# A change to a kernel

A Trainium2 kernel in Tile for eight cores. Each change is traced through the code before it is run; then its result is given, and at the end why.

## The inputs

From the reference program:

~~~python
D_MODEL = 1024
BATCH = 1
SEQ = 512
DEPTH = 2
CHUNK = 64
EPS = 1e-6
N_EVEN = (DEPTH + 1) // 2
N_ODD = DEPTH // 2
A_WIDTH = 512
A_BLOCKS = 8
A_BLOCK = A_WIDTH // A_BLOCKS
CONV_WIDTH = 4
RG_C = 8.0
B_HEADS = 8
B_HEAD_DIM = 64
B_WIDTH = B_HEADS * B_HEAD_DIM
LEFT_CHUNKS = 8
BAND = LEFT_CHUNKS + 1
REL_CLIP = 256
AB_IN = 2 * A_WIDTH + 3 * B_WIDTH
AB_MIX = A_WIDTH + B_WIDTH
C_HEADS = 8
C_DK = 128
C_DV = 128
C_WIDTH = C_HEADS * C_DK
C_IN = 2 * C_HEADS * C_DK + 2 * C_HEADS * C_DV
N_GROUPS = 4
EXPERTS_PER_GROUP = 8
N_EXPERTS = N_GROUPS * EXPERTS_PER_GROUP
TOP_K = 2
D_EXPERT = 512
MOE_BLOCK = 128
kernel_name = "hybrid_rglru_chunkattn_hgrn2_hmoe"
_drawn_inputs = setup_float32
def setup_float32(seed: int = 0) -> dict:
    key = jax.random.key(0)
    ks = jax.random.split(key, 24)
    def nrm(k, shape, scale):
        return jax.random.normal(k, shape, jnp.float32) * scale
    u = jax.random.uniform(ks[11], (N_EVEN, A_WIDTH), jnp.float32, minval=0.9, maxval=0.999)
    log_a = jnp.log(u) / RG_C
    rg_lambda = log_a - jnp.log(-jnp.expm1(log_a))
    return {
        "x": nrm(ks[0], (BATCH, SEQ, D_MODEL), 1.0),
        "norm_mix_g": 1.0 + nrm(ks[1], (DEPTH, D_MODEL), 0.02),
        "norm_ffn_g": 1.0 + nrm(ks[2], (DEPTH, D_MODEL), 0.02),
        "norm_final_g": 1.0 + nrm(ks[3], (D_MODEL,), 0.02),
        "ab_w_in": nrm(ks[4], (N_EVEN, D_MODEL, AB_IN), D_MODEL ** -0.5),
        "ab_conv_w": nrm(ks[5], (N_EVEN, CONV_WIDTH, A_WIDTH), CONV_WIDTH ** -0.5),
        "ab_conv_b": nrm(ks[6], (N_EVEN, A_WIDTH), 0.01),
        "rg_w_a": nrm(ks[7], (N_EVEN, A_BLOCKS, A_BLOCK, A_BLOCK), A_BLOCK ** -0.5),
        "rg_b_a": nrm(ks[8], (N_EVEN, A_WIDTH), 0.01),
        "rg_w_x": nrm(ks[9], (N_EVEN, A_BLOCKS, A_BLOCK, A_BLOCK), A_BLOCK ** -0.5),
        "rg_b_x": nrm(ks[10], (N_EVEN, A_WIDTH), 0.01),
        "rg_lambda": rg_lambda,
        "attn_rel_bias": nrm(ks[12], (N_EVEN, B_HEADS, 2 * REL_CLIP + 1), 0.1),
        "ab_w_out": nrm(ks[13], (N_EVEN, AB_MIX, D_MODEL), AB_MIX ** -0.5),
        "c_w_in": nrm(ks[14], (N_ODD, D_MODEL, C_IN), D_MODEL ** -0.5),
        "c_lb_logits": nrm(ks[15], (N_ODD + 1, C_WIDTH), 0.5),
        "c_norm_g": 1.0 + nrm(ks[16], (N_ODD, C_HEADS * C_DV), 0.02),
        "c_w_out": nrm(ks[17], (N_ODD, C_HEADS * C_DV, D_MODEL), (C_HEADS * C_DV) ** -0.5),
        "moe_router_group": nrm(ks[18], (DEPTH, D_MODEL, N_GROUPS), D_MODEL ** -0.5),
        "moe_router_expert": nrm(ks[19], (DEPTH, D_MODEL, N_EXPERTS), D_MODEL ** -0.5),
        "moe_w_gate": nrm(ks[20], (DEPTH, N_EXPERTS, D_MODEL, D_EXPERT), D_MODEL ** -0.5),
        "moe_w_up": nrm(ks[21], (DEPTH, N_EXPERTS, D_MODEL, D_EXPERT), D_MODEL ** -0.5),
        "moe_w_down": nrm(ks[22], (DEPTH, N_EXPERTS, D_EXPERT, D_MODEL), D_EXPERT ** -0.5),
    }
def setup_float32(seed=0):
    import zlib
    import numpy as np
    out = dict(_drawn_inputs(seed))
    spreads = {}
    factors = {'norm_final_g': 8.991, 'rg_b_a': 22.563, 'rg_b_x': 5.039, 'c_norm_g': 3.296}
    for name, (base, spread) in spreads.items():
        noise = np.random.default_rng([zlib.crc32(name.encode()), seed]).standard_normal(out[name].shape)
        drawn = base * np.exp(spread * noise) if base else spread * noise
        out[name] = __import__('jax').numpy.asarray(drawn.astype(out[name].dtype))
    for name, factor in factors.items():
        out[name] = (out[name] * factor).astype(out[name].dtype)
    return out
def setup_inputs():
    return {k: jnp.asarray(v).astype(jnp.bfloat16) for k, v in setup_float32(0).items()}
~~~

## The kernel

This version passes the check below. Parts that the changes do not touch are left out, as marked.

~~~python
import contextlib
import ml_dtypes
import numpy as np
import concourse.bass as bass
from concourse import mybir
from concourse.kernels.custom_comms import mesh
BF = mybir.dt.bfloat16
F32 = mybir.dt.float32
FR = mybir.dt.float32r
U8 = mybir.dt.uint8
I32 = mybir.dt.int32
ACT = mybir.ActivationFunctionType
OP = mybir.AluOpType
AX = mybir.AxisListType
G = [list(range(8))]
C8 = ("core_a", "core_b", "hbm")
CAP = 64
EPS = 1e-6
OVERFLOW = False
PACE = (2, 4, 0, 0)
def input_shard_spec():
    return {
# ... lines 23 to 40 left out
def const_table():
    p = np.arange(128)[:, None]
    f = np.arange(128)[None, :]
    ident = (p == f)
    anti = (p + f == 127)
    tri = (p < f)
    iota = np.broadcast_to(np.arange(1, CAP + 1)[None, :], (128, CAP))
    causal = ((p % 32) <= np.arange(32)[None, :])
    return np.ascontiguousarray(np.concatenate([ident, anti, tri, causal, iota], axis=1).astype(ml_dtypes.bfloat16))
def kernel(tc, ins, outs):
    with contextlib.ExitStack() as es:
        Kernel(tc, ins, outs, es).run()
class Kernel:
    def __init__(self, tc, ins, outs, es):
        self.tc, self.nc, self.ins, self.out = tc, tc.nc, ins, outs[0]
        self.cp = es.enter_context(tc.sbuf_pool(name="cp", bufs=1))
        self.wp = es.enter_context(tc.sbuf_pool(name="wp", bufs=4))
        self.ps = es.enter_context(tc.psum_pool(name="ps", bufs=8))
    def bank(self, shape, dt=F32):
        return self.ps.tile(shape, dt, name="bank", tag="bank")
    @contextlib.contextmanager
    def exchange(self, *outs):
        with self.tc.collective(replica_groups=G, shared_outs=list(outs), sems=len(outs)) as cc:
            sems = list(cc.sems)
            def send(dst, src, **pattern):
                sem = sems.pop(0)
                inc = cc.remote_dma_broadcast_einops(dst, src, remote_sem=sem, **(pattern or {"repeat": "R p f -> S p R f"}))
                cc.wait_inc(sem, inc, acquire=[dst])
            yield send
    def table(self, name):
        return self.nc.scalar.preload_act_table_set(name)
    def after(self, inst, gate):
        info = mybir.DependencyInfo(mybir.DependencyClass.Sync, mybir.DependencyReason.DATA)
        self.tc.add_manual_dep(inst.ins, gate.ins.name, info, reason="pace")
    def run(self):
        with self.tc.manual_schedule(engines={mybir.EngineType.Activation}):
            self.body()
    def body(self):
        with self.stage("m0"):
            self.load_early()
            self.prep()
            hT = self.mixer0()
            hT = self.project(0, hT)
        with self.stage("e0"):
            hT = self.moe(0, hT)
        with self.stage("m1"):
            hT = self.mixer1(hT)
            hT = self.project(1, hT)
        with self.stage("e1"):
            self.moe(1, hT)
    @contextlib.contextmanager
    def stage(self, name):
        with self.tc.sbuf_pool(name=name, bufs=1, reuse_waits="tile") as self.sp:
            yield
    def load_early(self):
        nc, ins, cp, sp = self.nc, self.ins, self.cp, self.sp
        self.wif = sp.tile([128, 8, 320], FR, name="wif")
        self.xn = sp.tile([128, 4, 1024], BF, name="xn", tag="xn")
        xv = ins["x"][0].rearrange("(t p) d -> p t d", p=128)
        tab = const_table()
        self.cb = cp.tile([128, tab.shape[1]], BF, name="cb")
        nc.scalar.dma_start(out=self.cb[:], in_=nc.inline_tensor(tab, name="cst_tab")[:, :])
        for t in range(4):
            nc.sync.dma_start(out=self.xn[:, t, :], in_=xv[:, t, :])
        self.rowsA = sp.tile([32, 128], BF, name="rowsA")
        nc.vector.memset(self.rowsA[:], 0.0)
        q = nc.scalar
        q.dma_start(out=self.rowsA[0:8, :], in_=ins["norm_mix_g"][0].rearrange("(k p) -> k p", p=128))
        ext = sp.tile([1, 640], BF, name="ext")
        q.dma_start(out=ext[0:1, 0:384], in_=ins["attn_rel_bias"][0, :, 129:513])
        g = nc.gpsimd
        self.spid = nc.sync.partition_id()
        self.vpid = nc.vector.partition_id()
        self.wi = sp.tile([128, 8, 320], BF, name="wi", tag="wi")
        wv = ins["ab_w_in"][0].rearrange("(k p) c -> p k c", p=128)
        for j in range(5):
            nc.sync.dma_start(out=self.wi[:, :, j * 64:(j + 1) * 64], in_=wv[:, :, bass.ds(self.spid * 64 + j * 512, 64)])
        q.dma_start(out=self.rowsA[8:12, 0:64], in_=ins["ab_conv_w"][0])
        q.dma_start(out=self.rowsA[12:13, 0:64], in_=ins["ab_conv_b"][:, :])
# ... lines 120 to 123 left out
        self.wgb = sp.tile([64, 2, 64], BF, name="wgb")
# ... lines 125 to 127 left out
        extd = nc.dram_tensor("extd", [1, 640], BF)
        g.dma_start(out=extd[:, :], in_=ext[:])
        self.toep = sp.tile([128, 512], BF, name="toep")
        src = extd[0:1, 0:512]
        g.dma_start(out=self.toep[:], in_=bass.AP(src.tensor, src.offset, [[1, 128], [1, 512]]))
        self.rowsB = cp.tile([64, 128], BF, name="rowsB")
# ... lines 134 to 138 left out
        self.wr = cp.tile([128, 2, 36], BF, name="wr")
# ... lines 140 to 144 left out
        self.wo = [cp.tile([128, 8, 128], BF, name="wo%d" % l) for l in range(2)]
        self.wc = cp.tile([128, 8, 512], BF, name="wc")
        self.gfin = cp.tile([128, 128], BF, name="gfin")
# ... lines 148 to 156 left out
    def piece(self, dst, src):
        self.pieces.append((dst, src))
    def expert_pieces(self, l):
        ins, wp = self.ins, self.wp
        for e in range(4):
            wg = wp.tile([128, 8, 512], BF, name="wg")
            wu = wp.tile([128, 8, 512], BF, name="wu")
            wd = wp.tile([128, 4, 1024], BF, name="wd")
            for w, name in ((wg, "moe_w_gate"), (wu, "moe_w_up"), (wd, "moe_w_down")):
                v = ins[name][l, e].rearrange("(k p) f -> p k f", p=128)
                n = v.shape[1] // 2
                for h in range(2):
                    self.piece(w[:, h * n:(h + 1) * n, :], v[:, h * n:(h + 1) * n, :])
            self.wexp.append((wg, wu, wd))
    def fetch(self, n, gate=None):
        for _ in range(min(n, len(self.pieces))):
            dst, src = self.pieces.pop(0)
            d = self.nc.sync.dma_start(out=dst, in_=src)
            if gate is not None:
                self.after(d, gate)
    def prep(self):
        nc, cp, sp = self.nc, self.cp, self.sp
        cb = self.cb
        self.table("natural_log_exp_and_others")
        self.idb, self.anti, self.tri, self.iota = cb[:, 0:128], cb[:, 128:256], cb[:, 256:384], cb[:, 416:416 + CAP]
        self.hGh = [cp.tile([128, 8, 256], BF, name="hGh%d" % h) for h in range(2)]
        self.lgG = [cp.tile([128, 8, 74], F32, name="lgG%d" % h) for h in range(2)]
        self.onesb = cp.tile([128, 128], BF, name="onesb")
        nc.vector.memset(self.onesb[:], 1.0)
        self.eps = cp.tile([128, 1], F32, name="eps")
        nc.vector.memset(self.eps[:], EPS)
        self.idf = cp.tile([128, 128], F32, name="idf")
        nc.gpsimd.tensor_copy(self.idf[:], self.idb)
        self.causal_i = cp.tile([128, 32], I32, name="ci")
        nc.gpsimd.tensor_copy(self.causal_i[:], cb[:, 384:416])
        self.va = sp.tile([128, 32], F32, name="va")
    def prep_gates(self):
        nc, sp, va = self.nc, self.sp, self.va
        t = sp.tile([64, 8], F32, name="lamt")
# ... lines 196 to 212 left out
        self.c8 = sp.tile([64, 2], F32, name="c8")
        v.tensor_scalar(self.c8[:, 0:1], t[:, 6:7], 4.0, None, OP.mult)
        v.tensor_scalar(self.c8[:, 1:2], t[:, 6:7], -4.0, None, OP.mult)
        self.hb = sp.tile([128, 1], F32, name="hb")
        v.tensor_scalar(self.hb[:], va[:, 14:15], 0.5, None, OP.mult)
        self.dconv = sp.tile([64, 4, 2, 64], FR, name="dconv")
        for j in range(4):
            v.tensor_scalar(self.dconv[:, j], self.idf[0:64, 0:64].unsqueeze(1).to_broadcast([64, 2, 64]), va[0:64, 8 + j:9 + j], None, OP.mult)
        self.wgr = sp.tile([64, 128], FR, name="wgr")
        v.tensor_copy(self.wgr[:], self.wgb[:].rearrange("p a b -> p (a b)"))
    def prep_late(self):
        nc, cp = self.nc, self.cp
        pv = self.bank([128, 64], BF)
        nc.tensor.transpose(pv[:], self.rowsB[:], self.idb[0:64, 0:64])
        vec = cp.tile([128, 64], F32, name="vec")
        self.vec = vec
        nc.vector.tensor_copy(vec[:], pv[:])
        self.wrf = cp.tile([128, 2, 36], F32, name="wrf")
        for l in range(2):
            nc.vector.tensor_scalar(self.wrf[:, l, :], self.wr[:, l, :], vec[:, bass.ds(self.vpid + 8 * l, 1)], None, OP.mult)
        lt = cp.tile([128, 8], F32, name="lbt")
        nc.vector.tensor_tensor(lt[:, 0:1], vec[:, 25:26], vec[:, 26:27], OP.subtract)
        nc.scalar.activation(lt[:, 1:2], lt[:, 0:1], ACT.Tanh, scale=0.5)
        nc.vector.tensor_scalar(lt[:, 2:3], lt[:, 1:2], -0.25, 0.25, OP.mult, OP.add)
        nc.vector.tensor_scalar(lt[:, 3:4], lt[:, 1:2], 0.25, 0.75, OP.mult, OP.add)
        nc.vector.tensor_scalar(lt[:, 4:5], lt[:, 2:3], -1.0, None, OP.mult)
        self.fb, self.fa, self.nfb = lt[:, 2:3], lt[:, 3:4], lt[:, 4:5]
    def rstd_of(self, ss, n, name):
        nc = self.nc
        o = self.sp.tile([128, n], F32, name="rstd_" + name)
        nc.scalar.activation(o[:], ss, ACT.Ln, scale=1.0 / 1024, bias=self.eps[:])
        nc.scalar.activation(o[:], o[:], ACT.Exp, scale=-0.5)
        return o
    def warm(self, n):
        pw = self.bank([128, 480])
        for _ in range(n):
            self.nc.tensor.matmul(pw[:], lhsT=self.idb, rhs=self.cb[:, 0:480], start=True, stop=True)
    def bcast_rows(self, rstd):
        nc, sp = self.nc, self.sp
        hl = sp.tile([128, 2, 4], BF, name="rhl")
        nc.vector.tensor_copy(hl[:, 0], rstd[:])
        nc.vector.tensor_tensor(hl[:, 1], rstd[:], hl[:, 0], OP.subtract)
        pb = self.bank([128, 512])
        for t in range(4):
            for j in range(2):
                nc.tensor.matmul(pb[:, t * 128:(t + 1) * 128], lhsT=hl[:, j, t:t + 1].to_broadcast([128, 128]), rhs=self.idb,
                                 start=j == 0, stop=j == 1)
        rb = sp.tile([128, 512], F32, name="rb")
        nc.scalar.copy(rb[:], pb[:])
        return rb
    def mixer0(self):
        nc, sp, va = self.nc, self.sp, self.va
        ss = sp.tile([128, 4], F32, name="ss0")
        junk = sp.tile([128, 1024], BF, name="junk", tag="junk")
        xT = sp.tile([128, 8, 512], FR, name="xT")
        for t in range(4):
            nc.scalar.activation(junk[:], self.xn[:, t, :], ACT.Square, accum_out=ss[:, t:t + 1])
            for h in range(2):
                pt = self.bank([128, 4, 128], BF)
                for k in range(4):
                    kk = h * 4 + k
                    nc.tensor.transpose(pt[:, k, :], self.xn[:, t, kk * 128:(kk + 1) * 128], self.idb)
                o = xT[:, h * 4:h * 4 + 4, t * 128:(t + 1) * 128]
                if h and t:
                    nc.scalar.copy(o, pt[:])
                else:
                    nc.vector.tensor_copy(o, pt[:])
        self.warm(9)
        pv = self.bank([128, 32], BF)
        nc.tensor.transpose(pv[:], self.rowsA[:], self.idb[0:32, 0:32])
        nc.vector.tensor_copy(va[:], pv[:])
        rstd = self.rstd_of(ss[:], 4, "a")
        for k in range(8):
            g = va[:, k:k + 1]
            nc.vector.tensor_scalar(self.wif[:, k, :], self.wi[:, k, :], g, None, OP.mult)
        wi = self.wif
        zA = self.bank([128, 512])
        zB = self.bank([128, 512])
        zV = self.bank([64, 512])
        for k in range(8):
            nc.tensor.matmul(zA[:], lhsT=wi[:, k, 0:128], rhs=xT[:, k, :], start=k == 0, stop=k == 7)
        rb = self.bcast_rows(rstd)
        for k in range(8):
            nc.tensor.matmul(zB[:], lhsT=wi[:, k, 128:256], rhs=xT[:, k, :], start=k == 0, stop=k == 7)
        self.prep_gates()
        self.fetch(16)
        xa = sp.tile([64, 515], FR, name="xa", tag="xa")
        nc.gpsimd.memset(xa[:, 0:3].bitcast(F32), 0.0)
        nc.vector.tensor_tensor(xa[:, 3:515], zA[0:64, :], rb[0:64, :], OP.mult)
        self.table("gelu_apprx_tanh_and_others")
        ga = sp.tile([64, 512], F32, name="ga", tag="ga")
        nc.vector.tensor_tensor(ga[:], zA[64:128, :], rb[64:128, :], OP.mult)
        gel = sp.tile([64, 512], F32, name="gel")
# ... lines 306 to 308 left out
            nc.tensor.matmul(pc[:], lhsT=self.dconv[:, j].rearrange("p a b -> p (a b)"), rhs=xa[:, j:j + 512], start=j == 0, stop=j == 3)
        for k in range(8):
            nc.tensor.matmul(zV[:], lhsT=wi[:, k, 256:320], rhs=xT[:, k, :], start=k == 0, stop=k == 7)
        qT = sp.tile([64, 512], FR, name="qT")
        kT = sp.tile([64, 512], FR, name="kT")
        nc.vector.scalar_tensor_tensor(qT[:], zB[0:64, :], 0.125, rb[0:64, :], OP.mult, OP.mult)
        nc.vector.tensor_tensor(kT[:], zB[64:128, :], rb[64:128, :], OP.mult)
        xc = sp.tile([128, 512], FR, name="xc")
        nc.scalar.activation(xc[:], pc[:], ACT.Identity, bias=va[:, 12:13])
        xcf = xc[:].bitcast(F32)
        pr = self.bank([128, 512])
        nc.tensor.matmul(pr[:], lhsT=self.wgr[:], rhs=xc[0:64, :], start=True, stop=True)
        th = sp.tile([128, 512], F32, name="th")
        nc.scalar.activation(th[:], pr[:], ACT.Tanh, scale=0.5, bias=self.hb[:])
        tt = sp.tile([64, 512], F32, name="ttanh", tag="ttanh")
        nc.scalar.activation(tt[:], th[0:64, :], ACT.Tanh, scale=self.c8[:, 1:2], bias=self.c8[:, 1:2])
        self.prep_late()
        self.table("natural_log_exp_and_others")
        td = sp.tile([128, 128], BF, name="td")
        nc.vector.tensor_copy(td[:], self.toep[:, 0:128])
        nc.vector.memset(td[0:64, 0:64], -1e30)
        vT = sp.tile([64, 512], BF, name="vT")
        nc.vector.tensor_tensor(vT[:], zV[:], rb[0:64, :], OP.mult)
        pvt = self.bank([128, 4, 64], BF)
        for t in range(4):
            nc.tensor.transpose(pvt[:, t, :], vT[:, t * 128:(t + 1) * 128], self.idb[0:64, 0:64])
        v = sp.tile([128, 4, 64], BF, name="v")
        nc.vector.tensor_copy(v[:], pvt[:])
        pSs = []
        for t in range(4):
            L = (t + 1) * 128
            pS = self.bank([128, 512])
            nc.tensor.matmul(pS[:, 0:L], lhsT=qT[:, t * 128:L], rhs=kT[:, 0:L], start=True, stop=False, skip_group_check=True)
            for k in range(t + 1):
                tp = td[:] if k == t else self.toep[:, (t - k) * 128:(t - k + 1) * 128]
                nc.tensor.matmul(pS[:, k * 128:(k + 1) * 128], lhsT=tp, rhs=self.anti, start=False, stop=k == t, skip_group_check=True)
            pSs.append(pS)
        a = sp.tile([64, 512], F32, name="a")
        l1 = sp.tile([64, 512], F32, name="l1")
        l2 = sp.tile([64, 512], F32, name="l2", tag="junk")
        ix = sp.tile([64, 512], F32, name="ix", tag="xa")
        hs = sp.tile([64, 512], F32, name="hs", tag="ga")
        mix = [sp.tile([128, 256], BF, name="mixA%d" % h) for h in range(2)]
        P = sp.tile([128, 4, 512], BF, name="P", tag="wi")
        mx = sp.tile([128, 4, 4], F32, name="mx")
        py = self.bank([128, 512])
        for t in range(4):
            nc.vector.tensor_reduce(mx[:, t, 0:1], pSs[t][:, 0:(t + 1) * 128], AX.X, OP.max, negate=True)
        def exp_of(t):
            L = (t + 1) * 128
            nc.scalar.activation(P[:, t, 0:L], pSs[t][:, 0:L], ACT.Exp, bias=mx[:, t, 0:1], accum_out=mx[:, t, 1:2])
        def attend(t):
            L = (t + 1) * 128
            nc.vector.reciprocal(mx[:, t, 2:3], mx[:, t, 1:2])
            nc.vector.tensor_scalar(P[:, t, 0:L], P[:, t, 0:L], mx[:, t, 2:3], None, OP.mult)
            pT = self.bank([128, 4, 128], BF)
            for k in range(t + 1):
                nc.tensor.transpose(pT[:, k, :], P[:, t, k * 128:(k + 1) * 128], self.idb)
            PT = sp.tile([128, 4, 128], BF, name="PT", bufs=2)
            nc.vector.tensor_copy(PT[:, 0:t + 1, :], pT[:, 0:t + 1, :])
            for k in range(t + 1):
                nc.tensor.matmul(py[64:128, t * 128:L], lhsT=v[:, k, :], rhs=PT[:, k, :], start=k == 0, stop=k == t)
# ... lines 371 to 379 left out
        attend(1)
        nc.vector.scalar_tensor_tensor(ix[:], ix[:], 0.5, l1[:], OP.mult, OP.mult)
        exp_of(2)
        exp_of(3)
        for h in range(2):
            sl = slice(h * 256, h * 256 + 256)
            if h == 0:
                nc.vector.tensor_tensor_scan(hs[:, sl], a[:, sl], ix[:, sl], 0.0, OP.mult, OP.add)
            else:
                nc.vector.tensor_tensor_scan(hs[:, sl], a[:, sl], ix[:, sl], hs[:, 255:256], OP.mult, OP.add)
                attend(2)
                attend(3)
            nc.vector.tensor_tensor(mix[h][0:64, :], hs[:, sl], gel[:, sl], OP.mult)
            nc.scalar.copy(mix[h][64:128, :], py[64:128, sl])
        xres = sp.tile([128, 512], F32, name="xres", tag="ttanh")
        nc.gpsimd.tensor_copy(xres[:].unsqueeze(1), xT[:].bitcast(F32)[:, bass.ds(nc.gpsimd.partition_id(), 1), :])
        return mix, xres
    def project(self, l, arg):
        nc, cp = self.nc, self.cp
        mix, res = arg
        both = self.sp.tile([128, 2, 8, 256], BF, name="mixG", tag="xn")
        mixG = [both[:, h] for h in range(2)]
        hp = self.bank([128, 512])
        hT = cp.tile([128, 512], F32, name="hT%d" % l)
        with self.exchange(*mixG) as send:
            for h in range(2):
                send(mixG[h], mix[h][:])
        for h in range(2):
            sl = slice(h * 256, h * 256 + 256)
            for r in range(8):
                i = nc.tensor.matmul(hp[:, sl], lhsT=self.wo[l][:, r, :], rhs=mixG[h][:, r, :], start=r == 0, stop=r == 7)
                if h == 0 and r == 0:
                    self.fetch(2, i)
            nc.vector.tensor_tensor(hT[:, sl], hp[:, sl], res[:, sl], OP.add)
        return hT
    def moe(self, l, hT):
        nc, tc, cp, sp = self.nc, self.tc, self.cp, self.sp
        last = l == 1
        sq = sp.tile([128, 512], BF, name="sq")
        pn = self.bank([128, 512])
        lgG, hGh, rstd = self.lgG, self.hGh, []
        lt = sp.tile([128, 4, 37], F32, name="lt")
        hn = None
        with self.exchange(lgG[0][:], lgG[1][:], hGh[0][:], hGh[1][:]) as send:
            for h in range(2):
                sl = slice(h * 256, h * 256 + 256)
                lg = self.bank([128, 2, 37])
                nc.scalar.activation(sq[:, sl], hT[:, sl], ACT.Square)
                for t in range(2):
                    s2 = slice(h * 256 + t * 128, h * 256 + t * 128 + 128)
                    nc.tensor.matmul(lg[:, t, 0:36], lhsT=hT[:, s2], rhs=self.wrf[:, l, :], start=True, stop=True)
                    nc.tensor.matmul(lg[:, t, 36:37], lhsT=sq[:, s2], rhs=self.onesb[:, 0:1], start=True, stop=True)
                lgs = sp.tile([128, 74], F32, name="lgs%d" % h)
                nc.vector.tensor_copy(lgs[:], lg[:].rearrange("p t c -> p (t c)"))
                send(lgG[h][:], lgs[:])
                for t in range(2):
                    s2 = slice(h * 256 + t * 128, h * 256 + t * 128 + 128)
                    nc.tensor.transpose(pn[:, s2], hT[:, s2], self.idf[:])
            if last:
                hn = cp.tile([128, 512], F32, name="hn32")
                nc.scalar.copy(hn[:], pn[:])
            for h in range(2):
                nc.vector.tensor_reduce(lt[:, 2 * h:2 * h + 2, :].rearrange("p t c -> p (t c)"), lgG[h][:].rearrange("p r c -> p c r"), AX.X, OP.add)
                rs = self.rstd_of(lt[:, 2 * h:2 * h + 2, 36], 2, "m%d" % h)
                rstd.append(rs)
                hb = sp.tile([128, 2, 128], BF, name="hb%d" % h)
                for t in range(2):
                    nc.scalar.activation(hb[:, t, :], pn[:, h * 256 + t * 128:h * 256 + t * 128 + 128], ACT.Copy, scale=rs[:, t:t + 1])
                send(hGh[h][:], hb[:].rearrange("p t d -> p (t d)"))
        s4 = sp.tile([128, 4, 8], F32, name="s4")
        col = lambda j: s4[:, :, j:j + 1]
        gl = lt[:, :, 0:4]
        nc.vector.tensor_reduce(col(0), gl, AX.X, OP.max)
        g4 = sp.tile([128, 4, 4], F32, name="g4")
        nc.vector.tensor_tensor(g4[:], gl, col(0).to_broadcast([128, 4, 4]), OP.subtract)
        oh = sp.tile([128, 4, 4], F32, name="oh")
        nc.vector.tensor_scalar(oh[:], g4[:], 0.0, -1e30, OP.is_lt, OP.mult)
        el = sp.tile([128, 4, 32], F32, name="el")
        nc.vector.tensor_tensor(el[:].rearrange("p t (g e) -> p t g e", g=4),
                                lt[:, :, 4:36].rearrange("p t (g e) -> p t g e", g=4),
                                oh[:].unsqueeze(3).to_broadcast([128, 4, 4, 8]), OP.add)
        nc.vector.tensor_reduce(col(2), el[:], AX.X, OP.max)
        o1 = sp.tile([128, 4, 32], F32, name="o1")
# ... lines 463 to 466 left out
        o2 = sp.tile([128, 4, 32], F32, name="o2")
        nc.vector.tensor_tensor(o2[:], el[:], col(3).to_broadcast([128, 4, 32]), OP.is_equal)
        mine = bass.ds(self.vpid * 4, 4)
        A = sp.tile([128, 4, 4], BF, name="A")
# ... lines 471 to 475 left out
        pos = sp.tile([128, 4, 4], F32, name="pos")
        i = nc.vector.scalar_tensor_tensor(pos[:], pp[:], 1.0, A[:], OP.add, OP.mult)
        self.fetch(30 if last else 8, i)
        S = self.slots(pos, hGh)
# ... lines 480 to 490 left out
        gt = sp.tile([128, 2, 4, 4], F32, name="gt")
# ... lines 492 to 494 left out
        ghl = sp.tile([128, 4, 2, 4], BF, name="ghl")
        nc.vector.tensor_copy(ghl[:, :, 0, :], gt[:, 0])
        nc.vector.tensor_tensor(ghl[:, :, 1, :], gt[:, 0], ghl[:, :, 0, :], OP.subtract)
        Aall = sp.tile([128, 4, 32], BF, name="Aall")
        nc.vector.tensor_tensor(Aall[:], o1[:], o2[:], OP.add)
        pcnt = self.bank([128, 32])
        for t in range(4):
            nc.tensor.matmul(pcnt[:], lhsT=self.onesb[:], rhs=Aall[:, t, :], start=t == 0, stop=t == 3)
        cnt = sp.tile([128, 1], I32, name="cnt")
        nc.vector.tensor_reduce(cnt[:], pcnt[:], AX.X, OP.max)
        xg = self.dispatch(l, S, hGh)
        gs = self.slot_gates(S, ghl)
        PT = self.slots_T(S, U8)
        PTu = sp.tile([128, 8, 1024], U8, name="PTu")
        PTG = sp.tile([128, 8, 1024], BF, name="PTG")
        YG = [sp.tile([128, 8, 128], BF, name="YG%d" % pr) for pr in range(2)]
        self.table("silu_and_others")
        with self.exchange(PTu[:], YG[0][:], YG[1][:]) as send:
            send(PTu[:], PT[:].rearrange("p s t -> p (s t)"))
            for pr in range(2):
                Y = self.experts(l, pr, xg, gs, pace=True)
                send(YG[pr][:], Y[:], rearrange="R P S F -> S P R F")
                if pr == 0:
                    for r in range(8):
                        if r % 2:
                            nc.scalar.copy(PTG[:, r, :], PTu[:, r, :])
                        else:
                            nc.vector.tensor_copy(PTG[:, r, :], PTu[:, r, :])
        self.table("natural_log_exp_and_others")
        if OVERFLOW:
# ... lines 525 to 531 left out
        if not last:
            po = [self.bank([128, 256]) for _ in range(2)]
            h2 = cp.tile([128, 512], F32, name="h2")
            h16 = cp.tile([128, 512], BF, name="h16")
            for s in range(2):
                for h in range(2):
                    sl = slice(h * 256, h * 256 + 256)
                    for r in range(8):
                        mm = nc.tensor.matmul(po[h][:], lhsT=YG[s][:, r, :], rhs=PTG[:, r, s * 512 + h * 256:s * 512 + h * 256 + 256],
                                         start=s == 0 and r == 0, stop=s == 1 and r == 7)
            self.fetch(1, mm)
            for h in range(2):
                sl = slice(h * 256, h * 256 + 256)
                nc.vector.tensor_tensor(h16[:, sl], po[h][:], hT[:, sl], OP.add)
                nc.vector.tensor_tensor(h2[:, sl], po[h][:], hT[:, sl], OP.add)
            return h2, h16
        po = [self.bank([128, 128]) for _ in range(4)]
        for s in range(2):
            for t in range(4):
                for r in range(8):
                    nc.tensor.matmul(po[t][:], lhsT=PTG[:, r, s * 512 + t * 128:s * 512 + (t + 1) * 128],
                                     rhs=YG[s][:, r, :], start=s == 0 and r == 0, stop=s == 1 and r == 7)
        h3 = sp.tile([128, 4, 128], F32, name="h3")
        pay = [sp.tile([128, 130], F32, name="pay%d" % h) for h in range(2)]
        sq3 = sp.tile([128, 4, 128], F32, name="sq3")
        ob = sp.tile([128, 4, 1024], BF, name="ob")
        ov = self.out[0].rearrange("(t p) d -> p t d", p=128)
        payG = [sp.tile([128, 8, 130], F32, name="payG%d" % h) for h in range(2)]
        with self.exchange(payG[0][:], payG[1][:]) as send:
            for h in range(2):
                t2 = slice(2 * h, 2 * h + 2)
                for t in range(2):
                    nc.vector.tensor_tensor(h3[:, 2 * h + t], po[2 * h + t][:], hn[:, h * 256 + t * 128:h * 256 + t * 128 + 128], OP.add)
                    nc.scalar.activation(sq3[:, 2 * h + t], h3[:, 2 * h + t], ACT.Square, accum_out=pay[h][:, 128 + t:129 + t])
                nc.vector.tensor_tensor(pay[h][:, 0:128].bitcast(BF).rearrange("p (t d) -> p t d", t=2), h3[:, t2],
                                        self.gfin[:].unsqueeze(1).to_broadcast([128, 2, 128]), OP.mult)
                send(payG[h][:], pay[h][:])
        for h in range(2):
            st = sp.tile([128, 2], F32, name="st%d" % h)
# ... lines 571 to 580 left out
    def slots(self, pos, hG):
        nc = self.nc
        P = self.sp.tile([128, 4, 4, CAP], BF, name="Pd")
        for t in range(4):
            nc.vector.tensor_tensor(P[:, t], pos[:, t, :].unsqueeze(2).to_broadcast([128, 4, CAP]),
                                    self.iota.unsqueeze(1).to_broadcast([128, 4, CAP]), OP.is_equal)
        return P
    def dispatch(self, l, P, hGh):
        nc = self.nc
        xg = self.sp.tile([128, 8, 4 * CAP], BF, name="xg")
        for k2 in range(4):
            px = self.bank([128, 2, 4 * CAP])
            for j in range(2):
                k = k2 * 2 + j
                for t in range(4):
                    nc.tensor.matmul(px[:, j, :], lhsT=hGh[t // 2][:, k, (t % 2) * 128:(t % 2) * 128 + 128],
                                     rhs=P[:, t].rearrange("p e s -> p (e s)"), start=t == 0, stop=t == 3)
                g = self.vec[:, 8 * l + k:8 * l + k + 1]
                if j == 0:
                    nc.scalar.activation(xg[:, k, :], px[:, j, :], ACT.Copy, scale=g)
                else:
                    nc.vector.tensor_scalar(xg[:, k, :], px[:, j, :], g, None, OP.mult)
        return xg
    def slot_gates(self, P, ghl):
        nc = self.nc
        gs = self.sp.tile([128, 2, 2, 4], F32, name="gs")
        gc = self.sp.tile([128, 2], F32, name="gc")
        pg = self.bank([128, 2, 8])
        w = 2 * CAP
        for pr in range(2):
            for t in range(4):
                nc.tensor.matmul(pg[0:w, pr, :], lhsT=P[:, t, 2 * pr:2 * pr + 2].rearrange("p e s -> p (e s)"),
                                 rhs=ghl[:, t].rearrange("p a e -> p (a e)"), start=t == 0, stop=t == 3)
        nc.vector.tensor_copy(gs[0:w].rearrange("p r a e -> p (r a e)"), pg[0:w].rearrange("p r c -> p (r c)"))
        for pr in range(2):
            for j in range(2):
                sl = slice(CAP * j, CAP * j + CAP)
                e = 2 * pr + j
                nc.vector.tensor_tensor(gc[sl, pr:pr + 1], gs[sl, pr, 0, e:e + 1], gs[sl, pr, 1, e:e + 1], OP.add)
        return gc
    def slots_T(self, P, dt=BF):
        nc = self.nc
        w = 2 * CAP
        PT = self.sp.tile([128, 2, 512], dt, name="PT%d" % (dt == BF))
        if w < 128:
            nc.vector.memset(PT[:], 0.0)
        for s in range(2):
            pt = self.bank([128, 512], BF)
            for t in range(4):
                nc.tensor.transpose(pt[0:w, t * 128:(t + 1) * 128], P[:, t, 2 * s:2 * s + 2].rearrange("p e s -> p (e s)"), self.idb)
            nc.scalar.copy(PT[0:w, s, :], pt[0:w, :])
        return PT
    def experts(self, l, pr, xg, gc, pace=False):
        nc, sp = self.nc, self.sp
        w = 2 * CAP
        Y = sp.tile([128, 8, 128], BF, name="Y", bufs=2)
# ... lines 637 to 639 left out
        for j in range(2):
# ... lines 641 to 643 left out
            sg = sp.tile([128, 4 * CAP], F32, name="sg", bufs=2)
            he = sp.tile([128, 4, CAP], BF, name="he", bufs=4)
# ... lines 646 to 668 left out
    def overflow(self, l, pos, hGh, ghl, res, last):
        nc, tc, sp = self.nc, self.tc, self.sp
        acc = sp.tile([128, 8, 512], BF, name="acc")
        nc.vector.memset(acc[:], 0.0)
        with tc.For_i(0, 512 // CAP - 1):
            nc.vector.tensor_scalar(pos[:], pos[:], float(-CAP), None, OP.add)
            P = self.slots(pos, hGh)
            xg = self.dispatch(l, P, hGh)
            gc = self.slot_gates(P, ghl)
            PT = self.slots_T(P)
# ... lines 679 to 684 left out
        accG = sp.tile([128, 8, 512], BF, name="accG")
# ... lines 686 to 695 left out
    def mixer1(self, arg):
        nc, sp, vec = self.nc, self.sp, self.vec
        hT, h16 = arg
        hGh = self.hGh
        sq = sp.tile([128, 512], BF, name="sq1")
        s1 = sp.tile([128, 4], F32, name="s1")
        sG = self.cp.tile([128, 8, 4], F32, name="sG")
# ... lines 703 to 714 left out
        def project_z(n, j, h):
            for k in range(8):
                i = nc.tensor.matmul(z[n][h][:], lhsT=wc[:, k, j * 128:(j + 1) * 128], rhs=hGh[h][:, k, :], start=k == 0, stop=k == 7)
            return i
        project_z("f", 1, 0)
        project_z("f", 1, 1)
        st = sp.tile([128, 4], F32, name="st1")
        nc.vector.tensor_reduce(st[:], sG[:].rearrange("p r t -> p t r"), AX.X, OP.add)
        rstd = self.rstd_of(st[:], 4, "c")
# ... lines 724 to 732 left out
        tf = sp.tile([128, 512], F32, name="tf")
        zz = sp.tile([128, 512], F32, name="zz", tag="zz")
        sq_ = sp.tile([128, 512], F32, name="silq")
        HALF = [slice(0, 256), slice(256, 512)]
        for h, sl in enumerate(HALF):
            nc.vector.tensor_tensor(tf[:, sl], z["f"][h][:], rb[:, sl], OP.mult)
            nc.scalar.activation(tf[:, sl], tf[:, sl], ACT.Tanh, scale=0.5)
        for h, sl in enumerate(HALF):
# ... lines 741 to 743 left out
        kk = sp.tile([128, 512], F32, name="kk")
        lf = sp.tile([128, 512], F32, name="lf")
        rm = sp.tile([128, 512], F32, name="rm")
        nc.gpsimd.memset(rm[:], 1.0)
        nc.gpsimd.memset(rm[:].rearrange("p (c s) -> p c s", s=32)[:, :, 0:1], 0.0)
        b = sp.tile([128, 16, 32], F32, name="b")
        bf = b[:].rearrange("p c s -> p (c s)")
        d = sp.tile([128, 16, 32], F32, name="d")
        df = d[:].rearrange("p c s -> p (c s)")
        gm = sp.tile([128, 16], F32, name="gm")
        e1 = sp.tile([128, 512], F32, name="e1")
        e2 = sp.tile([128, 512], F32, name="e2")
        qh = sp.tile([128, 512], BF, name="qh")
        kh = sp.tile([128, 512], BF, name="kh")
        v = sp.tile([128, 4, 128], BF, name="v1")
        for h, sl in enumerate(HALF):
# ... lines 760 to 762 left out
        vp = sp.tile([128, 4, 4, 128], BF, name="vp")
        nc.gpsimd.memset(vp[:], 0.0)
        Af = sp.tile([128, 4, 128], BF, name="Af")
# ... lines 766 to 770 left out
        for h, sl in enumerate(HALF):
# ... lines 772 to 788 left out
        sg = sp.tile([128, 512], F32, name="silg")
        zg = sp.tile([128, 512], F32, name="zg", tag="zz")
        for h, sl in enumerate(HALF):
# ... lines 792 to 797 left out
        kn = sp.tile([128, 4, 128], BF, name="kn")
# ... lines 799 to 809 left out
        for t in range(4):
            for r in range(4):
                o = t * 128 + r * 32
                nc.tensor.matmul(pa[32 * r:32 * r + 32, t, :], lhsT=kh[:, o:o + 32], rhs=qh[:, o:o + 32], start=True, stop=True)
        for r in range(4):
            sl = slice(32 * r, 32 * r + 32)
            nc.vector.copy_predicated(Af[sl, :, 32 * r:32 * r + 32], self.causal_i[sl, :].unsqueeze(1).to_broadcast([32, 4, 32]), pa[sl, :, :])
        Vst = sp.tile([128, 16, 128], F32, name="Vst")
        Wst = sp.tile([128, 16, 128], BF, name="Wst")
        nc.vector.tensor_copy(Vst[:, 0, :], pU[0][:, 0, :])
        for c in range(1, 16):
            nc.scalar.activation(Wst[:, c, :], Vst[:, c - 1, :], ACT.Copy, scale=gm[:, c - 1:c])
            if c < 15:
                nc.vector.scalar_tensor_tensor(Vst[:, c, :], Vst[:, c - 1, :], gm[:, c - 1:c], pU[c // 4][:, c % 4, :], OP.mult, OP.add)
        mix = [sp.tile([128, 256], BF, name="mixC%d" % h) for h in range(2)]
        for h in range(2):
            po = self.bank([128, 256])
            for t2 in range(2):
                t = 2 * h + t2
                nc.tensor.matmul(po[:, t2 * 128:(t2 + 1) * 128], lhsT=v[:, t, :], rhs=Af[:, t, :], start=True, stop=False, skip_group_check=True)
                for r in range(4):
                    c = t * 4 + r
                    if c > 0:
                        nc.tensor.matmul(po[:, t2 * 128 + r * 32:t2 * 128 + r * 32 + 32], lhsT=Wst[:, c, :], rhs=qh[:, c * 32:c * 32 + 32],
                                         start=False, stop=r == 3, skip_group_check=True)
            osq = sp.tile([128, 256], BF, name="osq%d" % h)
            nc.scalar.activation(osq[:], po[:], ACT.Square)
            pq = self.bank([128, 256])
            nc.tensor.matmul(pq[:], lhsT=self.onesb[:], rhs=osq[:], start=True, stop=True)
            rl = sp.tile([128, 256], F32, name="rl%d" % h)
            nc.scalar.activation(rl[:], pq[:], ACT.Ln, scale=1.0 / 128, bias=self.eps[:])
            nc.scalar.activation(rl[:], rl[:], ACT.Exp, scale=-0.5)
            osb = sp.tile([128, 256], F32, name="osb%d" % h)
# ... lines 843 to 846 left out
~~~

## The check

Each version is built for the chip and then run in the instruction-level simulator with its race detector on. The run must end, and the outputs must be finite and agree with the reference within bounds. A version can fail by a data race, a semaphore race, a deadlock, NaN or inf, wrong values, a read of memory that it has not written, or a refusal by the build. The simulator fills memory that was never written with NaN and refuses most reads of bytes that still belong to an earlier tile. Tile gives a tile its slot at its first write; tiles of one tag take their slots in the order in which the code first writes them, while other ready work may be reordered; a deadlock over slots is found when the kernel is built.

## Change 1, to the kernel above

~~~diff
--- before.py
+++ after.py
@@ -79,29 +79,27 @@
         with self.stage("m0"):
             self.load_early()
             self.prep()
-            hT = self.mixer0()
-            hT = self.project(0, hT)
+            mix = self.mixer0()
         with self.stage("e0"):
-            hT = self.moe(0, hT)
+            h = self.moe(0, mix)
         with self.stage("m1"):
-            hT = self.mixer1(hT)
-            hT = self.project(1, hT)
+            mix = self.mixer1(h)
         with self.stage("e1"):
-            self.moe(1, hT)
+            self.moe(1, mix)
     @contextlib.contextmanager
     def stage(self, name):
         with self.tc.sbuf_pool(name=name, bufs=1, reuse_waits="tile") as self.sp:
             yield
     def load_early(self):
         nc, ins, cp, sp = self.nc, self.ins, self.cp, self.sp
-        self.wif = sp.tile([128, 8, 320], FR, name="wif")
-        self.xn = sp.tile([128, 4, 1024], BF, name="xn", tag="xn")
+        self.wif = sp.tile([128, 8, 320], FR, name="wif", tag="wif")
+        self.xn = [sp.tile([128, 1024], BF, name="xn%d" % t, tag="x%d" % t) for t in range(4)]
         xv = ins["x"][0].rearrange("(t p) d -> p t d", p=128)
         tab = const_table()
         self.cb = cp.tile([128, tab.shape[1]], BF, name="cb")
         nc.scalar.dma_start(out=self.cb[:], in_=nc.inline_tensor(tab, name="cst_tab")[:, :])
         for t in range(4):
-            nc.sync.dma_start(out=self.xn[:, t, :], in_=xv[:, t, :])
+            nc.sync.dma_start(out=self.xn[t][:], in_=xv[:, t, :])
         self.rowsA = sp.tile([32, 128], BF, name="rowsA")
         nc.vector.memset(self.rowsA[:], 0.0)
         q = nc.scalar
@@ -180,6 +178,7 @@
         self.table("natural_log_exp_and_others")
         self.idb, self.anti, self.tri, self.iota = cb[:, 0:128], cb[:, 128:256], cb[:, 256:384], cb[:, 416:416 + CAP]
         self.hGh = [cp.tile([128, 8, 256], BF, name="hGh%d" % h) for h in range(2)]
+        self.mixG = cp.tile([128, 2, 8, 256], BF, name="mixG")
         self.lgG = [cp.tile([128, 8, 74], F32, name="lgG%d" % h) for h in range(2)]
         self.onesb = cp.tile([128, 128], BF, name="onesb")
         nc.vector.memset(self.onesb[:], 1.0)
@@ -239,7 +238,7 @@
         self.fb, self.fa, self.nfb = lt[:, 2:3], lt[:, 3:4], lt[:, 4:5]
     def rstd_of(self, ss, n, name):
         nc = self.nc
-        o = self.sp.tile([128, n], F32, name="rstd_" + name)
+        o = self.cp.tile([128, n], F32, name="rstd_" + name)
         nc.scalar.activation(o[:], ss, ACT.Ln, scale=1.0 / 1024, bias=self.eps[:])
         nc.scalar.activation(o[:], o[:], ACT.Exp, scale=-0.5)
         return o
@@ -266,18 +265,18 @@
         junk = sp.tile([128, 1024], BF, name="junk", tag="junk")
         xT = sp.tile([128, 8, 512], FR, name="xT")
         for t in range(4):
-            nc.scalar.activation(junk[:], self.xn[:, t, :], ACT.Square, accum_out=ss[:, t:t + 1])
+            nc.scalar.activation(junk[:], self.xn[t][:], ACT.Square, accum_out=ss[:, t:t + 1])
             for h in range(2):
                 pt = self.bank([128, 4, 128], BF)
                 for k in range(4):
                     kk = h * 4 + k
-                    nc.tensor.transpose(pt[:, k, :], self.xn[:, t, kk * 128:(kk + 1) * 128], self.idb)
+                    nc.tensor.transpose(pt[:, k, :], self.xn[t][:, kk * 128:(kk + 1) * 128], self.idb)
                 o = xT[:, h * 4:h * 4 + 4, t * 128:(t + 1) * 128]
                 if h and t:
                     nc.scalar.copy(o, pt[:])
                 else:
                     nc.vector.tensor_copy(o, pt[:])
-        self.warm(9)
+        self.warm(15)
         pv = self.bank([128, 32], BF)
         nc.tensor.transpose(pv[:], self.rowsA[:], self.idb[0:32, 0:32])
         nc.vector.tensor_copy(va[:], pv[:])
@@ -309,24 +308,25 @@
             nc.tensor.matmul(pc[:], lhsT=self.dconv[:, j].rearrange("p a b -> p (a b)"), rhs=xa[:, j:j + 512], start=j == 0, stop=j == 3)
         for k in range(8):
             nc.tensor.matmul(zV[:], lhsT=wi[:, k, 256:320], rhs=xT[:, k, :], start=k == 0, stop=k == 7)
-        qT = sp.tile([64, 512], FR, name="qT")
-        kT = sp.tile([64, 512], FR, name="kT")
+        qT = sp.tile([64, 512], FR, name="qT", tag="x0")
+        kT = sp.tile([64, 512], FR, name="kT", tag="x1")
         nc.vector.scalar_tensor_tensor(qT[:], zB[0:64, :], 0.125, rb[0:64, :], OP.mult, OP.mult)
         nc.vector.tensor_tensor(kT[:], zB[64:128, :], rb[64:128, :], OP.mult)
-        xc = sp.tile([128, 512], FR, name="xc")
+        xc = sp.tile([128, 512], FR, name="xc", tag="x2")
         nc.scalar.activation(xc[:], pc[:], ACT.Identity, bias=va[:, 12:13])
         xcf = xc[:].bitcast(F32)
         pr = self.bank([128, 512])
         nc.tensor.matmul(pr[:], lhsT=self.wgr[:], rhs=xc[0:64, :], start=True, stop=True)
-        th = sp.tile([128, 512], F32, name="th")
+        th = sp.tile([128, 512], F32, name="th", tag="x3")
         nc.scalar.activation(th[:], pr[:], ACT.Tanh, scale=0.5, bias=self.hb[:])
         tt = sp.tile([64, 512], F32, name="ttanh", tag="ttanh")
         nc.scalar.activation(tt[:], th[0:64, :], ACT.Tanh, scale=self.c8[:, 1:2], bias=self.c8[:, 1:2])
         self.prep_late()
         self.table("natural_log_exp_and_others")
         td = sp.tile([128, 128], BF, name="td")
-        nc.vector.tensor_copy(td[:], self.toep[:, 0:128])
-        nc.vector.memset(td[0:64, 0:64], -1e30)
+        nc.gpsimd.memset(td[0:64, 0:64], -1e30)
+        nc.scalar.copy(td[0:64, 64:128], self.toep[0:64, 64:128])
+        nc.scalar.copy(td[64:128, :], self.toep[64:128, 0:128])
         vT = sp.tile([64, 512], BF, name="vT")
         nc.vector.tensor_tensor(vT[:], zV[:], rb[0:64, :], OP.mult)
         pvt = self.bank([128, 4, 64], BF)
@@ -344,11 +344,11 @@
                 nc.tensor.matmul(pS[:, k * 128:(k + 1) * 128], lhsT=tp, rhs=self.anti, start=False, stop=k == t, skip_group_check=True)
             pSs.append(pS)
         a = sp.tile([64, 512], F32, name="a")
-        l1 = sp.tile([64, 512], F32, name="l1")
+        l1 = sp.tile([64, 512], F32, name="l1", tag="wif")
         l2 = sp.tile([64, 512], F32, name="l2", tag="junk")
         ix = sp.tile([64, 512], F32, name="ix", tag="xa")
         hs = sp.tile([64, 512], F32, name="hs", tag="ga")
-        mix = [sp.tile([128, 256], BF, name="mixA%d" % h) for h in range(2)]
+        mix = [self.cp.tile([128, 256], BF, name="mix%d" % h) for h in range(2)]
         P = sp.tile([128, 4, 512], BF, name="P", tag="wi")
         mx = sp.tile([128, 4, 4], F32, name="mx")
         py = self.bank([128, 512])
@@ -391,61 +391,58 @@
                 attend(3)
             nc.vector.tensor_tensor(mix[h][0:64, :], hs[:, sl], gel[:, sl], OP.mult)
             nc.scalar.copy(mix[h][64:128, :], py[64:128, sl])
-        xres = sp.tile([128, 512], F32, name="xres", tag="ttanh")
+        xres = self.cp.tile([128, 512], F32, name="xres", tag="xres")
         nc.gpsimd.tensor_copy(xres[:].unsqueeze(1), xT[:].bitcast(F32)[:, bass.ds(nc.gpsimd.partition_id(), 1), :])
         return mix, xres
-    def project(self, l, arg):
-        nc, cp = self.nc, self.cp
+    def moe(self, l, arg):
+        nc, tc, cp, sp = self.nc, self.tc, self.cp, self.sp
+        last = l == 1
         mix, res = arg
-        both = self.sp.tile([128, 2, 8, 256], BF, name="mixG", tag="xn")
-        mixG = [both[:, h] for h in range(2)]
-        hp = self.bank([128, 512])
-        hT = cp.tile([128, 512], F32, name="hT%d" % l)
+        hp = [self.bank([128, 256]) for _ in range(2)]
+        hT = cp.tile([128, 512], F32, name="hT", tag="hT")
+        mixG = [self.mixG[:, h] for h in range(2)]
+        sq = cp.tile([128, 512], BF, name="sq")
+        lgG, hGh, rstd = self.lgG, self.hGh, []
+        lt = cp.tile([128, 4, 37], F32, name="lt")
+        lgs = [cp.tile([128, 74], F32, name="lgs%d" % h) for h in range(2)]
+        hb = [cp.tile([128, 2, 128], BF, name="hb%d" % h) for h in range(2)]
+        hn = cp.tile([128, 512], F32, name="hn32", tag="xres") if last else None
+        PEV = {mybir.EngineType.PE, mybir.EngineType.DVE}
         with self.exchange(*mixG) as send:
             for h in range(2):
                 send(mixG[h], mix[h][:])
-        for h in range(2):
-            sl = slice(h * 256, h * 256 + 256)
-            for r in range(8):
-                i = nc.tensor.matmul(hp[:, sl], lhsT=self.wo[l][:, r, :], rhs=mixG[h][:, r, :], start=r == 0, stop=r == 7)
-                if h == 0 and r == 0:
-                    self.fetch(2, i)
-            nc.vector.tensor_tensor(hT[:, sl], hp[:, sl], res[:, sl], OP.add)
-        return hT
-    def moe(self, l, hT):
-        nc, tc, cp, sp = self.nc, self.tc, self.cp, self.sp
-        last = l == 1
-        sq = sp.tile([128, 512], BF, name="sq")
-        pn = self.bank([128, 512])
-        lgG, hGh, rstd = self.lgG, self.hGh, []
-        lt = sp.tile([128, 4, 37], F32, name="lt")
-        hn = None
-        with self.exchange(lgG[0][:], lgG[1][:], hGh[0][:], hGh[1][:]) as send:
+        with tc.manual_schedule(engines=PEV), self.exchange(lgG[0][:], lgG[1][:], hGh[0][:], hGh[1][:]) as send:
             for h in range(2):
                 sl = slice(h * 256, h * 256 + 256)
+                for r in range(8):
+                    i = nc.tensor.matmul(hp[h][:], lhsT=self.wo[l][:, r, :], rhs=mixG[h][:, r, :], start=r == 0, stop=r == 7)
+                    if h == 0 and r == 0:
+                        self.fetch(2, i)
+                nc.vector.tensor_tensor(hT[:, sl], hp[h][:], res[:, sl], OP.add)
                 lg = self.bank([128, 2, 37])
                 nc.scalar.activation(sq[:, sl], hT[:, sl], ACT.Square)
                 for t in range(2):
                     s2 = slice(h * 256 + t * 128, h * 256 + t * 128 + 128)
                     nc.tensor.matmul(lg[:, t, 0:36], lhsT=hT[:, s2], rhs=self.wrf[:, l, :], start=True, stop=True)
-                    nc.tensor.matmul(lg[:, t, 36:37], lhsT=sq[:, s2], rhs=self.onesb[:, 0:1], start=True, stop=True)
-                lgs = sp.tile([128, 74], F32, name="lgs%d" % h)
-                nc.vector.tensor_copy(lgs[:], lg[:].rearrange("p t c -> p (t c)"))
-                send(lgG[h][:], lgs[:])
                 for t in range(2):
                     s2 = slice(h * 256 + t * 128, h * 256 + t * 128 + 128)
-                    nc.tensor.transpose(pn[:, s2], hT[:, s2], self.idf[:])
-            if last:
-                hn = cp.tile([128, 512], F32, name="hn32")
-                nc.scalar.copy(hn[:], pn[:])
+                    nc.tensor.matmul(lg[:, t, 36:37], lhsT=sq[:, s2], rhs=self.onesb[:, 0:1], start=True, stop=True)
+                nc.vector.tensor_copy(lgs[h][:], lg[:].rearrange("p t c -> p (t c)"))
+                send(lgG[h][:], lgs[h][:])
+            pn = self.bank([128, 512])
+            for t in range(4):
+                s2 = slice(t * 128, t * 128 + 128)
+                nc.tensor.transpose(pn[:, s2], hT[:, s2], self.idf[:])
+            self.warm(14)
             for h in range(2):
                 nc.vector.tensor_reduce(lt[:, 2 * h:2 * h + 2, :].rearrange("p t c -> p (t c)"), lgG[h][:].rearrange("p r c -> p c r"), AX.X, OP.add)
                 rs = self.rstd_of(lt[:, 2 * h:2 * h + 2, 36], 2, "m%d" % h)
                 rstd.append(rs)
-                hb = sp.tile([128, 2, 128], BF, name="hb%d" % h)
                 for t in range(2):
-                    nc.scalar.activation(hb[:, t, :], pn[:, h * 256 + t * 128:h * 256 + t * 128 + 128], ACT.Copy, scale=rs[:, t:t + 1])
-                send(hGh[h][:], hb[:].rearrange("p t d -> p (t d)"))
+                    nc.scalar.activation(hb[h][:, t, :], pn[:, h * 256 + t * 128:h * 256 + t * 128 + 128], ACT.Copy, scale=rs[:, t:t + 1])
+                send(hGh[h][:], hb[h][:].rearrange("p t d -> p (t d)"))
+            if last:
+                nc.scalar.copy(hn[:], pn[:])
         s4 = sp.tile([128, 4, 8], F32, name="s4")
         col = lambda j: s4[:, :, j:j + 1]
         gl = lt[:, :, 0:4]
@@ -821,7 +818,7 @@
             nc.scalar.activation(Wst[:, c, :], Vst[:, c - 1, :], ACT.Copy, scale=gm[:, c - 1:c])
             if c < 15:
                 nc.vector.scalar_tensor_tensor(Vst[:, c, :], Vst[:, c - 1, :], gm[:, c - 1:c], pU[c // 4][:, c % 4, :], OP.mult, OP.add)
-        mix = [sp.tile([128, 256], BF, name="mixC%d" % h) for h in range(2)]
+        mix = [self.cp.tile([128, 256], BF, name="mix%d" % h) for h in range(2)]
         for h in range(2):
             po = self.bank([128, 256])
             for t2 in range(2):
~~~

### Trace

1. The hunks, in order.
- `body`: `project` is dropped, and `moe` now takes `(mix, res)`.
- `load_early`: `wif` gets a tag, and `xn` becomes four 2048-byte tiles with tags x0 to x3.
- `prep`: `mixG` (8192 bytes) enters cp.
- `rstd_of`: its tiles move from sp to cp.
- `mixer0`: it reads `self.xn[t]` and calls `warm(15)`. qT, kT, xc and th take tags x0 to x3. td is built by GpSimd and ScalarE. l1 takes tag wif, and mix and xres move to cp.
- `moe`: it absorbs the projection. hp becomes two banks. hT, sq, lt, lgs, hb and hn live in cp. PE and DVE are under manual scheduling, pn moves later and `warm(14)` is added.
- `mixer1`: its mix moves to cp.

2. Do the values handed between stages outlive their pools? The m0 pool closes after `mixer0`, and `moe(0, mix)` then reads mix and xres. Both come from `self.cp.tile(...)`, and cp stays open in the ExitStack. wo, wrf, idf, onesb and eps are in cp as well. The `mixer1` lines shown end before its return, so the residual it hands over cannot be seen.

3. Tag reuse in m0. xn[t] is [128,1024] BF, 2048 bytes, and is last read by the Square and transposes of row t. qT is [64,512] FR, 2048 bytes. qT's first write needs zB, which needs all of xT, so every xn reader is earlier in code. xc and th are also 2048 bytes each. Tag wif has 8\*320\*4 = 10240 bytes, and its last reader is the zV matmul. The first l1 write falls in omitted lines, after its `tile()` call and therefore after the zV loop in code. No slot wait points forward.

4. Is td fully written? GpSimd's `memset(td[0:64, 0:64], -1e30)` covers the masked corner. ScalarE writes td[0:64,64:128] and td[64:128,0:128]. The union is [128,128], with the same values as before. All operands are SBUF, so GpSimd is legal, and the ScalarE copies keep rows 64..127 on rows 64..127. The readers are the `lhsT=tp` matmuls, later in code.

5. The `moe` matmuls. For h=0, r=0 starts hp[0], r=1..7 accumulate and r=7 stops. h=1 does the same in another bank. Each is [128,256] F32, 1024 bytes, within one bank. Each lg matmul has start=True and stop=True, so clearing has_written bits in the bank harms no open sum: as the Trainium skill's PSUM page says, a start clears bits and not data. Moving the column-36 matmuls after both 0:36 matmuls therefore leaves the data intact. sq is written by ScalarE before them in code, and hT by DVE before that.

6. Bank slots under manual PE order. The first writes run hp0, lg0, hp1, lg1, pn, pw, which is six of eight with none released. hp0 is released by the hT add, lg0 by the lgs copy, and pw has no reader beyond its own 14 writes. pn lives until the hb activations and, for l=1, the hn copy. Nothing in the PE order needs a seventh bank before those readers. `warm` reads cb[:,0:480], and cb has 128\*3+32+64 = 480 columns.

7. Can manual order across PE, DVE and ACT form a cycle? On every listed engine the waits point backward in code. The lgG reduce at h=0 follows both lgG sends, and hb follows the pn transposes. The hGh sends follow hb, and the h=1 reduce does not depend on hGh. `fetch(2, i)` gates a sync DMA on an already coded matmul. No forward edge appears. What a nested manual_schedule does with ACT cannot be seen, but program order is acyclic either way.

8. Shared mixG across layers. In layer 1 a peer writes mixG remotely, and the last local readers are layer 0's wo matmuls. `shared_outs=list(outs)` names both halves, so the collective's ready signal stands after those readers. The readers of the new data follow `acquire=[dst]`. The two halves have separate sems, popped once each.

9. Other cp reuse. hn32 takes tag xres, and xres is last read by the layer 0 hT adds. hT has one tag, and layer 0's last shown reader is the h2 add, before `moe(1)`. mix0 and mix1 are rewritten in `mixer1` after the layer 0 sends. These are tracked tile releases pointing backward.

10. Does space still close? cp grew while only m0 and m1 were trimmed heavily. The limit in the Trainium skill's SBUF page is 224 KiB active less 16 KiB of descriptor scratch, about 208 KiB, or 212992 bytes. wp holds wg, wu and wd of 8192 each, 4 slots: 98304.

11. cp after the change, in bytes per partition:
- cb 960, rowsB 128, wr 144, wo 4096, wc 8192, gfin 256: 13776.
- hGh 8192, lgG 4736: 26704.
- onesb 256, eps 4, idf 512, ci 128, vec 256, wrf 288, lbt 32: 28180.
- hT 2048, h2 2048, h16 1024, xres/hn32 2048: 35348.
- mixG 8192: 43540.
- sq 1024, lt 592, lgs 592, hb 1024, mix 1024: 47796.
- sG 128, printed rstd tiles 48: 47972.

12. Stage e1, printed tiles only:
- s4 128, g4 64, oh 64, el, o1 and o2 1536, A 32, pos 64, Pd 2048: 3936.
- gt 128, ghl 64, Aall 256, cnt 4: 4388.
- xg 4096, gs and gc 72, PT 1024: 9580.
- PTu 8192, PTG 16384, YG 4096: 38252.
- Y 2\*2048, sg 2\*1024, he 4\*512: 46444.
- h3 2048, pay 1040, sq3 2048, ob 8192, payG 8320: 68092.
- st 16: 68108.

No two of these share a tag, so each has its own slot.

13. Sum for e1: 98304 + 47972 + 68108 = 214384, which is 1392 above 212992 before any unseen tile of `experts`. The same count for the old code has cp near 37500 and e1 near 71400, about 207200, which fits. This resolves against the passing version. The net growth is near 7 KiB in e1, because mixG was formerly only in the m0 and m1 pools and is now resident throughout.

14. Other stages. m0 was about 75000 and loses th, xc, qT, kT (8192), l1 (2048) and mix (1024), leaving about 63800. With cp and wp that is about 210100, which fits. m1 is about 52300 and fits. e0 lacks the 21664 bytes of h3, pay, sq3, ob, payG and st, and fits. Only e1 goes over. The sum depends on the 16 KiB carveout being exact and on each tag being reserved for the pool's life. The page words the usable size as approximate, so this is strong but not certain.

15. Weighing. Ordering, banks, semaphores and reuse all close. The riskiest new access is the layer 1 remote write to mixG, closed by `shared_outs=list(outs)`. The one fault found is the byte total of e1, met at build time before anything runs. The forecast is a refusal for lack of SBUF space, with moderate confidence because the margin is about 1.4 KiB.

Verdict before the run: the build refuses it (chance of passing: 38 in 100).

### Result

The version was refused by the build.

~~~text
ValueError: Not enough space for pool "e1" with 66.65625 kb per partition, max_allocated=0 in MemoryType.SB. There was 64.625 kb per partition left
Pool allocated at kernel.py:110
~~~

## Trying a fix

Steps 10 to 13 found it: "e1" asks 66.65625 kb, 68256 bytes, step 12's 68108 plus 148 of padding to 32 bytes, against 64.625 kb, 66176 bytes, left after `mixG` joined `cp`. At least 2080 bytes must go; `ob` can take `PTG`'s slot, dead by then and local.

~~~diff
--- before.py
+++ after.py
@@ -504,5 +504,5 @@
         PT = self.slots_T(S, U8)
         PTu = sp.tile([128, 8, 1024], U8, name="PTu")
-        PTG = sp.tile([128, 8, 1024], BF, name="PTG")
+        PTG = sp.tile([128, 8, 1024], BF, name="PTG", tag="PTG")
         YG = [sp.tile([128, 8, 128], BF, name="YG%d" % pr) for pr in range(2)]
         self.table("silu_and_others")
@@ -552,5 +552,5 @@
         pay = [sp.tile([128, 130], F32, name="pay%d" % h) for h in range(2)]
         sq3 = sp.tile([128, 4, 128], F32, name="sq3")
-        ob = sp.tile([128, 4, 1024], BF, name="ob")
+        ob = sp.tile([128, 4, 1024], BF, name="ob", tag="PTG")
         ov = self.out[0].rearrange("(t p) d -> p t d", p=128)
         payG = [sp.tile([128, 8, 130], F32, name="payG%d" % h) for h in range(2)]
~~~

`ob` needs 8192 bytes and `PTG` holds 16384, so e1 falls to 60064 bytes against 66176. The last printed readers of `PTG` are the `po` matmuls, coded before `ob` exists, so the slot wait points backward. The m0 pool counts near 63900 bytes and should fit. The remaining risk is a fault in scheduling or in the collectives that the build never reached. Chance of passing: 82 in 100.

The patched version passed the check.

The run confirms that the smaller `e1` builds and passes the check; the patched version was not run on a chip. It cures the fault, since the space demand really falls. It gives up only a possible overlap: `ob` cannot be written before the last `PTG` reader. The writes and reads of `ob` fall in left-out lines, so for their order after the `PTG` readers the try rests on the passing run. All of the change stays. `h3` in the slot of `Pd` and `sq3` in that of `xg` would also free enough, 4096 bytes, untested.

## Why change 1 failed

The build's message shows the rule: a pool must fit in the bytes per partition still left when it is allocated. Tile rounds each tile up to 32 bytes per partition, which the message does not say but its figure for `e1` bears out. `cp` is open for the whole kernel, so every stage pool pays for what it holds. Before the change `mixG` stood in the `m0` and `m1` pools, which are closed while `e1` is open.

On a chip. The build refuses this version, so no program exists and nothing reaches a chip.

The trace in hindsight. The forecast was right. Step 13 decided it, on the sums of steps 10 to 12, and named the real cause, `mixG` "now resident throughout".

Step 11 is false in the term "rowsB 128". `rowsB` is [64,128] BF, so 256 bytes. Its `cp` total becomes 48100, and step 13's "1392 above 212992" becomes 1520. Rounding to 32 bytes accounts for most of the distance to the true shortfall of 2080.

Step 12's sum recounts exactly and meets the message after that rounding, so "any unseen tile of `experts`" adds nothing. Step 14's doubt about the carveout likely closes: about 212,800 less 98304 for `wp` and the space left leaves about 48,300 for `cp`, close to the count.

The failing version never ran, so the orderings of steps 7 to 9 first met the check in the patched version, which passed. Step 3 rested on left-out lines for the first `l1` write, and step 9 on the last shown reader of `hT`.

To carry over. When a change moves tiles from per-stage pools into a pool that stays open for the whole kernel, add up every stage again in bytes with each tile rounded up to 32. The stage that overflows may be one, like `e1`, that never held the largest moved tile.
